# A change to a kernel

A Trainium2 kernel in raw Bass. Each change is traced through the code before it is run; then its result is given, and at the end why.

## The inputs

From the reference program:

~~~python
D_MODEL = 1024
BATCH = 1
SEQ = 256
DEPTH = 2
CHUNK = 64
Q_BLOCK = 128
A_HEADS = 8
A_HEAD_DIM = 64
A_WIDTH = A_HEADS * A_HEAD_DIM
IDX_HEADS = 8
IDX_DIM = 64
TOPK_MAX = 256
B_WIDTH = 512
B_GROUPS = 8
SHORT_CONV = 3
C_WIDTH = 512
POOL_WINDOWS = (2, 4, 8, 16)
C_GROUPS = len(POOL_WINDOWS)
C_GROUP_DIM = C_WIDTH // C_GROUPS
D_HEADS = 8
D_NOPE = 64
D_ROPE = 32
D_V = 64
Q_LORA = 384
KV_LORA = 256
ROPE_BASE = 10000.0
D_FF = 2816
FFN_CONV = 3
LN_EPS = 1e-5
RMS_EPS = 1e-6
DN_ALPHA = (2 * DEPTH) ** 0.25
DN_BETA = (8 * DEPTH) ** -0.25
NEG = -1e30
EVEN_SIZES = (A_WIDTH, A_WIDTH, A_WIDTH, IDX_HEADS * IDX_DIM, IDX_DIM, IDX_HEADS,
              B_WIDTH, B_WIDTH, B_WIDTH)
EVEN_IN = sum(EVEN_SIZES)
EVEN_OUT = A_WIDTH + B_WIDTH
ODD_SIZES = (C_WIDTH, Q_LORA, KV_LORA, D_ROPE)
ODD_IN = sum(ODD_SIZES)
ODD_OUT = C_WIDTH + D_HEADS * D_V
N_EVEN = (DEPTH + 1) // 2
N_ODD = DEPTH // 2
DEPTH_2 = 1
HEAD_DIM = 64
N_HEADS_SB = 8
N_HEADS_FOX = 8
N_HEADS_MOBA = 8
def setup_inputs(seed=0):
    out = dict(first_inputs(seed))
    for name, value in second_inputs(seed + 1).items():
        if name != "x":
            out[name + "_2"] = value
    return out
def setup_inputs(seed=0):
    import zlib
    import numpy as np
    out = dict(_drawn_inputs(seed))
    spreads = {}
    factors = {'ada_b': 3.943,
     'ln_mix_g': 3.239,
     'ln_mix_b': 2.726,
     'ln_ffn_g': 3.396,
     'ln_ffn_b': 3.044,
     'q_norm_g': 8.0,
     'w_uq': 3.067,
     'kv_norm_g': 8.0,
     'norm_mix_2': 4.403,
     'norm_mlp_2': 9.459,
     'norm_final_2': 7.376}
    for name, (base, spread) in spreads.items():
        noise = np.random.default_rng([zlib.crc32(name.encode()), seed]).standard_normal(out[name].shape)
        drawn = base * np.exp(spread * noise) if base else spread * noise
        out[name] = __import__('jax').numpy.asarray(drawn.astype(out[name].dtype))
    for name, factor in factors.items():
        out[name] = (out[name] * factor).astype(out[name].dtype)
    return out
~~~

## The kernel

This version passes the check below. Parts that the changes do not touch are left out, as marked.

~~~python
from contextlib import ExitStack
import numpy as np
import concourse.bass as bass
from concourse import mybir
ALU = mybir.AluOpType
ACT = mybir.ActivationFunctionType
AX = mybir.AxisListType
F32 = mybir.dt.float32
F32R = mybir.dt.float32r
P = 128
S = 256
TT = S // P
D = 1024
KD = D // P
DH = 64
HEADS = 8
CHUNK = 64
TOPK = S // 4
D_FF = 2816
NB_FF = D_FF // P
# ... lines 21 to 38 left out
UC = 256
CHUNKW = KD * UC
AC = 512
MOD_BLOCKS = 6 * D // AC
# ... lines 43 to 73 left out
DSA, MLA, FOX, MOBA = range(4)
ATT_SET = {DSA: 0, MLA: 0, FOX: 0, MOBA: 1}
def build(nc, W, consts, out):
# ... lines 77 to 83 left out
    G_QKV = {DSA: [unit("qkv", ev_in, UC * j, UC, KD) for j in range(6)]}
    G_CX = []
# ... lines 86 to 88 left out
    G_BG = [unit("bg", ev_in, 2120 + UC * j, UC, KD) for j in range(2)]
    G_EO = [unit("ev_out", W["ev_w_out"][0], UC * j, UC, KD) for j in range(4)]
# ... lines 91 to 98 left out
    FFN_G0 = [ffn_units(0, W["ffn_w_up"][0], NB_FF, D_FF)]
# ... lines 100 to 103 left out
    def head_unit(name, src, h0, nh, c0, nc_, nkt):
        units.append(dict(name=name, width=nkt * nh * nc_, n=nh * nc_, nh=nh, hc=nc_, h0=h0, c0=c0, nkt=nkt,
                          src=src, kind="heads"))
# ... lines 107 to 114 left out
    G_QKV[FOX] = [unit("qkv", w2in, 1536 + UC * j, UC, KD) for j in range(6)]
    G_QKV[MOBA] = [unit("qkv", w2in, 3080 + UC * j, UC, KD) for j in range(6)]
# ... lines 117 to 129 left out
    turns = {}
    used, filled = [0] * 8, [0] * 8
    def turn(name, bank):
        filled[bank] += name[0] != "pv" and not (name[0] == "acc" and name[2] == 3)
        turns[name] = (bank, used[bank], filled[bank])
# ... lines 135 to 142 stand in the diff
    turn("stage", 6)
    turn(("modc", 0, 0), 7)
# ... lines 145 to 151 left out
    for h in range(HEADS):
        turn(("idx", h), h % 3)
    turn("wi", 6)
    att_turns(DSA)
    for half in range(2):
        turn(("modr", 0, 0, half), half)
    turn(("modc", 0, 1), 7)
    for half in range(2):
        turn(("modr", 0, 1, half), 6 + half)
    ht_turns(1)
    ffn_turns(0)
    turn(("modc", 1, 0), 6)
    ht_turns(2)
    for w in range(2):
        for half in range(2):
# ... lines 167 to 181 left out
    for st in range(HEADS + 2):
# ... lines 183 to 191 left out
    with ctx:
        def sb(name, shape, dt=F32):
            return ctx.enter_context(nc.sbuf_tensor(name, shape, dt))
        def sem(name):
            return ctx.enter_context(nc.semaphore(name))
# ... lines 197 to 199 left out
        rawd = [sb(f"raw_down{i}", [P, D]) for i in range(2)]
        down = sb("down", [P, 2, 2, D], F32R)
        accg = sb("accg", [P, 6 * D])
# ... lines 203 to 209 stand in the diff
        ada1 = sb("ada1", [P, CHUNKW])
        cst = sb("consts", [P, N_CONST])
        work = sb("work", [P, 3072])
        grow = sb("gate_rows", [P, 2, D])
        cols = sb("cols", [P, 512])
        small = sb("small", [P, 256])
# ... lines 216 to 225 stand in the diff
            return att[:, a, 1024:2048].rearrange("p (b t) -> p b t", b=4)
        def vv(a):
            return att[:, a, 2048:3072].rearrange("p (t n) -> p t n", t=TT)
# ... lines 229 to 231 left out
        stage = [work[:, P * i:P * (i + 1)] for i in range(4)]
# ... lines 233 to 242 left out
        cond = cols[:, 440:448]
# ... lines 244 to 283 left out
        krT = att[:, 1, 512:768]
        sq_scr = att[:, 1, 768:768 + Q_LORA]
        latn = att[:, 1, 1152:1152 + 1280].rearrange("p (t n) -> p t n", t=TT)
# ... lines 287 to 310 stand in the diff
        cg_ready, yb_hi = sem("cg_ready"), sem("yb_hi")
        tap_done, gate_done, silu_done, prod_done, act_hi, act_lo = (sem(n) for n in (
            "tap_done", "gate_done", "silu_done", "prod_done", "act_hi", "act_lo"))
        lat_sq, lat_norm, lat_hi, lat_lo = sem("lat_sq"), sem("lat_norm"), sem("lat_hi"), sem("lat_lo")
        pool_ready, pool_hi, pool_lo, rot_ready, pool_zero = (sem(n) for n in (
            "pool_ready", "pool_hi", "pool_lo", "rot_ready", "pool_zero"))
        f_log, c_ready = sem("f_log"), sem("c_ready")
        z_ready, soft_log, w_ready = sem("z_ready"), sem("soft_log"), sem("w_ready")
        gate_ready, mix_ready, mix_hi = sem("gate_ready"), sem("mix_ready"), sem("mix_hi")
# ... lines 320 to 324 left out
        def full(eng, name):
            b, _, k = turns[name]
            eng.wait_ge(bank_full[b], k)
            return bank[b]
        def evacuated(eng, name):
            b, k, _ = turns[name]
            eng.wait_ge(bank_free[b], k + 1)
        def free(name):
            return bank_free[turns[name][0]]
        def unit_full(eng, g):
            eng.wait_ge(bank_full[4 + g % 2], g // 2 + 1)
            return bank[4 + g % 2]
        def unit_evacuated(eng, g):
            eng.wait_ge(bank_free[4 + g % 2], g // 2 + 1)
        def unit_free(g):
            return bank_free[4 + g % 2]
        class Chain:
            def __init__(self, eng, semaphore):
                self.eng, self.sem, self.base, self.k = eng, semaphore, 0, 0
            def mark(self, ins):
                self.k += 1
                ins.then_inc(self.sem, 1)
                return self.k
            def need(self, k):
                self.eng.wait_ge(self.sem, self.base + k)
# ... lines 350 to 358 left out
        for a, fill in ((FOX, G_QKV[MOBA]), (MOBA, G_QKVS)):
            halves = [(g, part) for g in fill for part in range(2)]
            FILL[a] = {st: [halves[st + 1]] for st in range(HEADS + 2)}
            FILL[a][0] = halves[:2]
# ... lines 363 to 373 stand in the diff
        STAGED = [(stage[0][0:12, :], rows(W["ev_conv_w"][0])), (stage[0][12:16, :], rows(W["pool_scale"])),
                  (stage[0][16:19, :], rows(W["q_norm_g"])), (stage[0][19:21, :], rows(W["kv_norm_g"])),
                  (stage[0][21:29, :], rows(W["norm_mix_2"])), (stage[0][29:37, :], rows(W["norm_mlp_2"])),
# ... lines 377 to 379 left out
                  (bfor, W["b_forget_2"].rearrange("a n -> n a"))]
        for layer in range(2):
            for part in range(2):
# ... lines 383 to 389 stand in the diff
            def load_unit(g):
                u, s = units[g], g % 2
                if g >= 2:
                    sp_.wait_ge(lo_up, g - 1)
                if u["kind"] == "pair":
                    dst = raw[s][:, :].rearrange("p (t a n) -> p t a n", t=KD, a=2)
                    for a in range(2):
                        src = u["src"][:, u["c0"][a]:u["c0"][a] + P].rearrange("(t p) n -> p t n", p=P)
                        sp_.dma_start(dst[:, :, a, :], src).then_inc(raw_in[s], 16)
                elif u["kind"] == "heads":
                    nkt, n = u["nkt"], u["n"]
                    for lo, hi in ((0, 1), (1, nkt)):
                        for t in range(lo, hi):
                            dst = raw[s][:, t * n:(t + 1) * n].rearrange("p (h c) -> p h c", h=u["nh"])
                            src = u["src"][t * P:(t + 1) * P, u["h0"]:u["h0"] + u["nh"], u["c0"]:u["c0"] + u["hc"]]
                            sp_.dma_start(dst, src).then_inc(raw_in[s], 16)
                else:
                    nkt, n = u["nkt"], u["n"]
                    dst = raw[s][:, 0:nkt * n].rearrange("p (t n) -> p t n", t=nkt)
                    src = u["src"][:, u["c0"]:u["c0"] + n].rearrange("(t p) n -> p t n", p=P)
# ... lines 410 to 448 stand in the diff
                sp_.wait_ge(lo_up, b + (g0 - 1))
                if u["kind"] == "pair":
                    dst = raw[s][:, :].rearrange("p (t a n) -> p t a n", t=KD, a=2)
                    for a in range(2):
                        src = u["src"][:, bass.ds(b * P + a * D_FF, P)].rearrange("(t p) n -> p t n", p=P)
                        sp_.dma_start(dst[:, :, a, :], src).then_inc(raw_in[s], 16)
                else:
                    dst = raw[s][:, 0:KD * P].rearrange("p (t n) -> p t n", t=KD)
                    for a in range(2):
                        src = u["src"][a * 512:(a + 1) * 512, bass.ds(b * P, P)].rearrange("(t p) n -> p t n", p=P)
                        sp_.dma_start(dst[:, 4 * a:4 * a + 4, :], src).then_inc(raw_in[s], 16)
            def load_down(f, b, k):
                d0 = FFN_D0[f]
                if not (isinstance(b, int) and d0 + b < 2):
                    sp_.wait_ge(lo_dn, b + (d0 - 1))
# ... lines 464 to 470 stand in the diff
                load_down(f, 0, 0)
                with sp_.Fori(1, FFN_NB[f] // 2) as i:
                    for k in range(2):
                        load_up(f, 2 * i + k, i, k)
                        load_down(f, 2 * i + (k - 1), 1 - k)
                load_down(f, FFN_NB[f] - 1, 1)
# ... lines 477 to 483 stand in the diff
                load_unit(g)
            evacuated(sp_, ("modr", 1, 1, 1))
            sp_.dma_start(pool_w, W["pool_w"][0].rearrange("g c d -> c g d")).then_inc(pw_in, 16)
# ... lines 487 to 492 left out
            for tt in range(TT):
                sp_.wait_ge(row_ready, 13 + tt)
                sp_.dma_start(out[0, P * tt:P * (tt + 1), :], xn[:, tt, :]).then_inc(out_done, 16)
            sp_.wait_ge(out_done, 16 * TT)
# ... lines 497 to 502 left out
        def _(pool):
            def lo_unit(g):
# ... lines 505 to 508 left out
                nc.gpsimd.tensor_tensor(ul[g % 2][:, 0:w], raw[g % 2][:, 0:w], uh[g % 2][:, 0:w].bitcast(F32),
                                        ALU.subtract).then_inc(lo_up, 1)
            def lo_down(d):
                pool.wait_ge(hi_dn, d + 1)
                s = d % 2
                nc.gpsimd.tensor_tensor(down[:, s, 1, :], rawd[s][:, :], down[:, s, 0, :].bitcast(F32),
                                        ALU.subtract).then_inc(lo_dn, 1)
            def power(n, src, w, eps):
                pool.wait_ge(var_ready, n + 1)
                nc.gpsimd.tensor_scalar(rstd[:, 0:w], src, eps, None, ALU.add).then_inc(pool_chain, 1)
# ... lines 519 to 529 stand in the diff
                lo_down(d0)
                def body(i, k):
# ... lines 532 to 534 left out
                    nc.gpsimd.tensor_tensor(ul[s][:, 0:w], raw[s][:, 0:w], uh[s][:, 0:w].bitcast(F32),
                                            ALU.subtract).then_inc(lo_up, 1)
                    pool.wait_ge(hi_dn, b + (d0 + 2))
                    nc.gpsimd.tensor_tensor(down[:, 1 - k, 1, :], rawd[1 - k][:, :], down[:, 1 - k, 0, :].bitcast(F32),
                                            ALU.subtract).then_inc(lo_dn, 1)
# ... lines 540 to 578 left out
        def _(act):
            link = Chain(act, act_chain)
            def hi_unit(g):
# ... lines 582 to 587 left out
                nc.scalar.activation(uh[s][:, 0:w], raw[s][:, 0:w], ACT.Copy).then_inc(hi_up, 1)
            def hi_down(d):
# ... lines 590 to 592 left out
                    act.wait_ge(down_done, d - 1)
                nc.scalar.activation(down[:, s, 0, :], rawd[s][:, :], ACT.Copy).then_inc(hi_dn, 1)
# ... lines 595 to 603 stand in the diff
                                     ).then_inc(unit_free(g), 1)
                hi_unit(g + 2)
# ... lines 606 to 618 left out
            def evac_pt(a, h):
# ... lines 620 to 622 left out
                nc.scalar.activation(PT[h % 2], b[:, 0:384], ACT.Copy).then_inc(free(("tr", a, h)), 1)
            def out_high(a, p):
                act.wait_ge(pv_done, att_count(a, 2 * p + 1))
                b = bank[turns["pv", a, p][0]]
                nc.scalar.activation(ATT_OUT[a][0][:, p, :], b[:, 0:256], ACT.Copy).then_inc(o_hi, 1)
# ... lines 628 to 643 left out
            def ffn(f):
                g0, d0, nb = FFN_G0[f], FFN_D0[f], FFN_NB[f]
                w = units[g0]["width"]
                half = units[g0]["kind"] == "pair"
                act0 = sum(FFN_NB[:f])
                hi_down(d0)
                def body(i, k, fixed):
                    b, s = 2 * i + k, (g0 + k) % 2
                    prod = bank[6][:, S * k:S * (k + 1)]
                    def act_high():
                        nc.scalar.activation(acth[k], prod, ACT.Copy).then_inc(act_hi, 1)
                    act.wait_ge(bank_full[4 + s], i + ((g0 + k) // 2 + 1))
                    if half:
                        cw = conv_w[f]
                        nc.scalar.activation(fv[k], bank[4 + s][:, 0:256], ACT.Copy,
                                             scale=cw[:, bass.ds(b + 2 * 44, 1)])
                        nc.scalar.activation(fg[k], bank[4 + s][:, 256:512], ACT.Copy,
                                             scale=cw[:, bass.ds(b + (2 * 44 + 22), 1)]).then_inc(tap_done, 1)
                    else:
                        nc.scalar.activation(fv[k], bank[4 + s][:, 0:256], ACT.Relu).then_inc(tap_done, 1)
# ... lines 664 to 667 left out
                    else:
                        act.wait_ge(raw_in[s], i * 32 + (raw_need[g0 + k] + 32))
                        nc.scalar.activation(uh[s][:, 0:w], raw[s][:, 0:w], ACT.Copy).then_inc(hi_up, 1)
                    if half:
                        act.wait_ge(gate_done, b + (act0 + 1))
                        if not (fixed and act0 + b == 0):
# ... lines 674 to 680 stand in the diff
                        act.wait_ge(prod_done, b + (act0 + 1))
                        act_high()
# ... lines 683 to 685 left out
                    else:
                        act.wait_ge(rawd_in[1 - k], i * 16 + (16 * ((d0 + k + 1) // 2) + 16))
                        act.wait_ge(down_done, b + d0)
                        nc.scalar.activation(down[:, 1 - k, 0, :], rawd[1 - k][:, :], ACT.Copy).then_inc(hi_dn, 1)
# ... lines 690 to 696 left out
            act.dma_start(stage_c, W["c"].rearrange("a (b n) -> (a b) n", n=P)).then_inc(c_in, 16)
            i0, i1 = CONST_AT["ident"]
            act.dma_start(cst[:, i0:i1], consts[:, i0:i1]).then_inc(c_in, 16)
            for dst, src in STAGED:
                act.dma_start(dst, src).then_inc(stage_in, 16)
# ... lines 702 to 705 left out
            nc.scalar.activation(cond, b[:, 0:KD], ACT.Exp, scale=-1.0).then_inc(cond_exp, 1)
# ... lines 707 to 725 left out
            def cg(i, g):
# ... lines 727 to 729 left out
                nc.scalar.activation(cgb[i % 2], b[:, 0:256], ACT.Copy).then_inc(cg_ready, 1)
# ... lines 731 to 733 left out
            def gated(g):
                act.wait_ge(bg_ready, g - G_BG[0] + 1)
# ... lines 736 to 744 left out
            act.wait_ge(row_ready, 2)
# ... lines 746 to 752 left out
            for g in G_Z:
                n = units[g]["n"]
                b = unit_full(act, g)
                nc.scalar.activation(zrow[:, :, at:at + n], b[:, 0:2 * n].rearrange("p (t n) -> p t n", t=TT),
                                     ACT.Copy).then_inc(unit_free(g), 1)
                hi_unit(g + 2)
# ... lines 759 to 765 stand in the diff
                act.wait_ge(lat_sq, 2 * tt + 1)
                nc.scalar.activation(sq_scr[:, 0:KV_LORA], zrow[:, tt, Q_LORA:Q_LORA + KV_LORA], ACT.Square,
# ... lines 768 to 771 left out
            for i, (k0, k1) in enumerate(((0, 2), (2, 4), (4, 5))):
                evacuated(act, f"latT{i}")
                n = k1 - k0
                nc.scalar.activation(lat_h[:, k0:k1, :], lat_f[:, 512 * (i % 2):512 * (i % 2) + 256 * n]
                                     .rearrange("p (k t) -> p k t", k=n), ACT.Copy).then_inc(lat_hi, 1)
# ... lines 777 to 786 left out
            nc.scalar.activation(krT, b[:, 0:256], ACT.Copy).then_inc(free("krT"), 1)
# ... lines 788 to 852 left out
        def _(pe):
            def begin(name):
                b, k, _ = turns[name]
                if k:
                    pe.wait_ge(bank_free[b], k)
                return bank[b]
            def done(ins, name):
                ins.then_inc(bank_full[turns[name][0]], 1)
# ... lines 861 to 869 left out
            def unit_cols(g, mh, ml, blocks=(0, P), ready=None, part=None):
# ... lines 871 to 873 left out
                for i, c in enumerate(blocks):
                    if part not in (None, i):
                        continue
                    for kt in range(nkt):
                        if ready and i == 0:
                            pe.wait_ge(*ready(kt))
# ... lines 880 to 884 left out
            def unit_rows(g, sth, stl, ready=None, order=None, part=None):
# ... lines 886 to 888 left out
                for tt in range(TT):
                    if part not in (None, tt):
                        continue
                    for i, kt in enumerate(order):
                        if ready and tt == 0:
                            pe.wait_ge(*ready(kt))
                        a, t = slice(kt * n, kt * n + n), slice(P * tt, P * (tt + 1))
                        mm = product(o[:, n * tt:n * (tt + 1)], sth[:, kt, t], stl[:, kt, t], uh[s][:, a], ul[s][:, a],
                                     i == 0, i == len(order) - 1)
# ... lines 898 to 904 stand in the diff
                    if ready is not None:
                        pe.wait_ge(row_ready, ready + tt)
                    for kt in range(KD):
# ... lines 908 to 911 left out
            def mod_columns(layer, parts):
                name = ("modc", layer, parts[0])
                o = begin(name)
                for i, part in enumerate(parts):
# ... lines 916 to 930 stand in the diff
            def score(a, h):
                o = begin(("score", a, h))
                p0, blk = DH * (h % 2), h // 2
                q, k = qT(ATT_SET[a])[p0:p0 + DH, blk, :], kT(ATT_SET[a])[p0:p0 + DH, blk, :]
                for tt, (c0, n) in enumerate(((0, P), (P, S))):
                    t = slice(P * tt, P * (tt + 1))
                    one = a in (DSA, MOBA)
                    mm = nc.tensor.matmul(o[:, c0:c0 + n], q[:, t], k[:, 0:n], start=True, stop=one)
                    if a == MLA:
                        r0 = D_ROPE * (h % 4)
                        mm = nc.tensor.matmul(o[:, c0:c0 + n], qrT[r0:r0 + D_ROPE, h // 4, t],
                                              krT[r0:r0 + D_ROPE, 0:n], start=False, stop=True,
                                              tile_position=(r0, 0))
                    if a == FOX:
                        mm = nc.tensor.matmul(o[:, c0:c0 + n], ident[0:8, h:h + 1].to_broadcast([8, P]),
                                              f_t[1][:, 0:n], start=False, stop=True)
                done(mm, ("score", a, h))
# ... lines 948 to 952 left out
            def weighted(a, h, t, set_):
# ... lines 954 to 956 left out
                nc.tensor.matmul(o[p0:p0 + DH, 0:S], v[:, 0, DH * h:DH * (h + 1)], t[:, 0:S], start=True, stop=False)
                nc.tensor.matmul(o[p0:p0 + DH, P:S], v[:, 1, DH * h:DH * (h + 1)], t[:, S:S + P],
# ... lines 959 to 967 stand in the diff
                        if st == 2:
                            for g in v_units:
# ... lines 970 to 977 left out
            def ffn(f):
# ... lines 979 to 981 left out
                def up(i, k, ready=None, fixed=False):
# ... lines 983 to 985 left out
                    for j, c in enumerate(range(0, n, P)):
                        for kt in range(KD):
                            if ready and j == 0:
                                pe.wait_ge(*ready(kt))
# ... lines 990 to 1016 left out
            pe.wait_ge(c_in, 32)
# ... lines 1018 to 1032 stand in the diff
            pe.wait_ge(wi_rows, 1)
            o = begin("wi")
# ... lines 1035 to 1186 left out
        def _(dve):
            link = Chain(dve, dve_chain)
            V = nc.vector
            def modulation_add(s, kt, q, acc, out_):
                w, dst = ada[s][:, AC * q:AC * (q + 1)], out_ if kt == KD - 1 else acc
                if kt == 0:
# ... lines 1193 to 1199 stand in the diff
                for q in range(KD // 2):
                    ins = modulation_add(s, KD // 2 * s + q, q, acc, accg[:, AC * block:AC * (block + 1)])
                    if q < KD // 2 - 1:
                        link(ins)
                ins.then_inc(ada_acc, 1)
            def mod_columns(layer, parts):
                name = ("modc", layer, parts[0])
                o = full(dve, name)
                for i, part in enumerate(parts):
                    sh, sc = (modT[:, layer, 16 * part + 8 * k:16 * part + 8 * k + 8] for k in range(2))
                    link(V.scalar_tensor_tensor(sc, o[:, 16 * i + 8:16 * i + 16], 1.0, sc, ALU.add, ALU.add))
                    ins = V.tensor_tensor(sh, o[:, 16 * i:16 * i + 8], sh, ALU.add)
                    if part != parts[-1]:
                        link(ins)
                ins.then_inc(free(name), 1)
                evacuated(dve, name)
            def mod_rows(layer, w):
                dve.wait_ge(grow_in, 32 if layer == 0 else 16 * (3 + w))
                for half in range(2):
                    name = ("modr", layer, w, half)
                    o, c = full(dve, name), slice(512 * half, 512 * (half + 1))
                    V.scalar_tensor_tensor(grow[:, w, c], o[:, :], 1.0, grow[:, w, c], ALU.add, ALU.add
                                           ).then_inc(free(name), 1)
# ... lines 1223 to 1242 stand in the diff
                link(V.bn_aggr(mv[:, tt, :], bnst[:, tt, 0:6 * chunks]))
            def layer_norm(n, rows):
# ... lines 1245 to 1254 left out
                for tt in range(TT):
                    V.scalar_tensor_tensor(x[:, tt, :], x[:, tt, :], rstd[:, tt:tt + 1], lnrow[:, 1, :],
                                           ALU.mult, ALU.add).then_inc(row_ready, 1)
                dve.wait_ge(row_ready, 2 * (rows + 1))
# ... lines 1259 to 1263 left out
            def rms_rows(n, scale):
                dve.wait_ge(rstd_ready, n + 1)
                for tt in range(TT):
                    V.tensor_scalar(xn[:, tt, :], x[:, tt, :], rstd[:, tt:tt + 1], scale, ALU.mult, ALU.mult
                                    ).then_inc(row_ready, 1)
# ... lines 1269 to 1334 left out
            def ffn(f):
                g0, d0, nb = FFN_G0[f], FFN_D0[f], FFN_NB[f]
                half = units[g0]["kind"] == "pair"
                act0 = sum(FFN_NB[:f])
                def body(i, k):
# ... lines 1340 to 1346 left out
                    def modulation(q):
# ... lines 1348 to 1350 left out
                        ins.then_inc(ada_acc, 1)
                    dve.wait_ge(tap_done, b + (act0 + 1))
                    if half:
                        gate = link.mark(tap(1, 1))
                        value = link.mark(tap(0, 1))
                        link.need(gate)
                        tap(1, 2).then_inc(gate_done, 1)
# ... lines 1358 to 1365 stand in the diff
                        V.tensor_tensor(prod, fv[k], prod, ALU.mult).then_inc(prod_done, 1)
                        if f == 0:
                            link.need(step)
                            step = modulation(1)
                    else:
                        V.tensor_tensor(prod, bank[4 + s][:, 0:S], fv[k], ALU.mult).then_inc(bank_free[4 + s], 1)
                    dve.wait_ge(act_hi, b + (act0 + 1))
                    V.tensor_tensor(actl[k], prod, acth[k].bitcast(F32), ALU.subtract).then_inc(act_lo, 1)
# ... lines 1374 to 1393 left out
                mark = gated(0) if f < 2 else None
                for j, (tt, i) in enumerate(chunks):
                    c, o = slice(512 * i, 512 * (i + 1)), bank[j]
                    if f < 2:
# ... lines 1398 to 1401 left out
                        mark = after
                    else:
# ... lines 1404 to 1407 left out
                        V.tensor_tensor(x[:, tt, c], x[:, tt, c], o[:, :], ALU.add).then_inc(free(("acc", f, j)), 1)
# ... lines 1409 to 1417 left out
            dve.wait_ge(cond_exp, 1)
            link(V.tensor_scalar(cond, cond, 1.0, None, ALU.add))
# ... lines 1420 to 1437 stand in the diff
                r = bank[turns["idx", h][0]]
                if h:
                    evacuated(dve, ("idx", h - 1))
                for tt, (c0, n) in enumerate(((0, P), (P, S))):
                    w, d, t = wi[:, 8 * tt + h:8 * tt + h + 1], idx[:, c0:c0 + n], r[:, c0:c0 + n]
                    if h == 0:
                        ins = V.tensor_scalar(d, t, w, None, ALU.mult)
# ... lines 1445 to 1452 stand in the diff
                d = idx[:, c0:c0 + n]
                link(V.tensor_tensor(d, d, C("chunk")[:, P:S] if tt == 0 else C("chunk"), ALU.add))
                for _ in range(TOPK // 8):
                    link(V.max(top8, d))
                    link(V.match_replace(d, top8, d, REMOVED))
# ... lines 1458 to 1464 stand in the diff
                p_ = o[:, S:2 * S]
                link(V.tensor_tensor(p_, p_, cgb[b % 2], ALU.mult))
                link(V.tensor_scalar(ybc[:, b, :], p_, ev_conv[:, 8 + b:9 + b], None, ALU.mult))
                for back in (1, 2):
                    w = ev_conv[:, 4 * (2 - back) + b:4 * (2 - back) + b + 1]
                    ins = V.scalar_tensor_tensor(ybc[:, b, back:S], p_[:, 0:S - back], w, ybc[:, b, back:S],
                                                 ALU.mult, ALU.add)
# ... lines 1472 to 1477 stand in the diff
                    i = g - G_BG[0]
                    o = unit_full(dve, g)[:, :].rearrange("p (k t) -> p k t", k=2)
                    V.tensor_tensor(o, o, ybc[:, 2 * i:2 * i + 2, :], ALU.mult).then_inc(bg_ready, 1)
# ... lines 1481 to 1494 stand in the diff
            h_columns(1, modT[:, 0, 24:32], modT[:, 0, 16:24])
            mod_rows(0, 1)
            ffn(0)
# ... lines 1498 to 1504 stand in the diff
            link(V.tensor_scalar(var[:, 0:2], sqs[:, 0:2], 1.0 / Q_LORA, RMS_EPS, ALU.mult, ALU.add))
            V.tensor_scalar(var[:, 2:4], sqs[:, 2:4], 1.0 / KV_LORA, RMS_EPS, ALU.mult, ALU.add).then_inc(var_ready, 1)
# ... lines 1507 to 1554 left out
            for gi, win in enumerate(WINDOWS):
                src, w, n = upad[:, gi, :], 1, 0
                while w < win:
                    dst = pp[n % 2]
                    link(V.tensor_tensor(dst[:, PAD:PAD + S], src[:, PAD:PAD + S], src[:, PAD - w:PAD + S - w], ALU.add))
                    src, w, n = dst, 2 * w, n + 1
# ... lines 1561 to 1675 left out
~~~

## The check

Each version is built for the chip and then run in the instruction-level simulator with its race detector on. The run must end, and the outputs must be finite and agree with the reference within bounds. A version can fail by a data race, a semaphore race, a deadlock, NaN or inf, wrong values, a read of memory that it has not written, or a refusal by the build. The simulator fills memory that was never written with NaN and refuses most reads of bytes that still belong to an earlier tile.

## Change 1, to the kernel above

~~~diff
--- before.py
+++ after.py
@@ -135,8 +135,8 @@
         used[bank] += 1
     def att_turns(a):
         for h in range(HEADS):
-            turn(("score", a, h), h % 3)
-            turn(("tr", a, h), h % 3)
+            turn(("score", a, h), h % 4)
+            turn(("tr", a, h), h % 4)
             if h % 2 == 0:
                 turn(("pv", a, h // 2), 6 + h // 2 % 2)
     turn("cond", 6)
@@ -203,7 +203,7 @@
         x = sb("x", [P, TT, D])
         hh = sb("h_hi", [P, KD, S], F32R)
         hl = sb("h_lo", [P, KD, S], F32R)
-        hf = sb("h_full", [P, 4 * S])
+        hf = sb("h_full", [P, KD, S])
         yh = sb("y_hi", [P, KD, S], F32R)
         yl = sb("y_lo", [P, KD, S], F32R)
         att = sb("att", [P, 2, 3072])
@@ -216,10 +216,11 @@
         def C(name):
             return cst[:, CONST_AT[name][0]:CONST_AT[name][1]]
         ident, ones = C("ident"), C("ones")
-        ada = [att[:, 1, 0:CHUNKW], ada1[:, :]]
+        ada = [att[:, 1, 0:CHUNKW], ada1[:, :], att[:, 0, 0:CHUNKW], accg[:, 4 * D:4 * D + CHUNKW]]
         kiT = att[:, 1, 2304:2560]
-        qiT = hf[:, :].rearrange("p (b t) -> p b t", b=4)
-        ybc = hf[:, :].rearrange("p (b t) -> p b t", b=4)
+        hff = hf[:, :, :].rearrange("p k t -> p (k t)")
+        qiT = hf[:, 0:4, :]
+        ybc = hf[:, 0:4, :]
         def qT(a):
             return att[:, a, 0:1024].rearrange("p (b t) -> p b t", b=4)
         def kT(a):
@@ -287,24 +288,26 @@
         downf = down[:, :, :, :].rearrange("p a b n -> p (a b n)")
         lat_h = downf[:, 0:1280].rearrange("p (k t) -> p k t", k=5)
         lat_l = downf[:, 1280:2560].rearrange("p (k t) -> p k t", k=5)
-        lat_f = hf[:, :]
+        lat_f = hff[:, 0:4 * S]
         gates = accg[:, :].rearrange("p (k t) -> p k t", k=24)
         o_h = [yh[:, 0:4, :], yh[:, 4:8, :], downf[:, 0:1024].rearrange("p (k t) -> p k t", k=4)]
         o_l = [yl[:, 0:4, :], yl[:, 4:8, :], downf[:, 1024:2048].rearrange("p (k t) -> p k t", k=4)]
-        f_t = [hf[0:8, 256 * i:256 * (i + 1)] for i in range(4)]
+        f_t = [hf[0:8, i, :] for i in range(4)]
         bank = [ctx.enter_context(nc.psum_tensor(f"bank{i}", [P, 512], F32)) for i in range(8)]
         bank_full = [sem(f"bank_full{i}") for i in range(8)]
         bank_free = [sem(f"bank_free{i}") for i in range(8)]
         raw_in = [sem(f"raw_in{i}") for i in range(2)]
         rawd_in = [sem(f"rawd_in{i}") for i in range(2)]
         ada_in = [sem(f"ada_in{i}") for i in range(2)]
+        mod_in = [sem(f"mod_in{i}") for i in range(4)]
         hi_up, lo_up, hi_dn, lo_dn = sem("hi_up"), sem("lo_up"), sem("hi_dn"), sem("lo_dn")
         down_done = sem("down_done")
         c_in, stage_in, const_in, x_in, ln_in, pw_in, grow_in, out_done = (sem(n) for n in (
             "c_in", "stage_in", "const_in", "x_in", "ln_in", "pool_w_in", "gate_rows_in", "out_done"))
         dve_chain, act_chain, pool_chain = sem("dve_chain"), sem("act_chain"), sem("pool_chain")
-        cond_exp, ada_acc = sem("cond_exp"), sem("ada_acc")
-        row_ready, h_hi, h_lo = sem("row_ready"), sem("h_hi"), sem("h_lo")
+        cond_exp, ada_acc, mod_done = sem("cond_exp"), sem("ada_acc"), sem("mod_done")
+        row_ready, h_hi = sem("row_ready"), sem("h_hi")
+        h_lo = [sem("h_lo_even"), sem("h_lo_odd")]
         var_ready, rstd_ready = sem("var_ready"), sem("rstd_ready")
         idx_relu, wi_rows, bg_ready = sem("idx_relu"), sem("wi_rows"), sem("bg_ready")
         max_ready, exp_done, pv_done, o_hi = (sem(n) for n in ("max_ready", "exp_done", "pv_done", "o_hi"))
@@ -363,11 +366,18 @@
             FILL[a][HEADS + 1] = halves[-2:]
         FILL["stick"] = {i: [(G_GATE[i], 0), (G_GATE[i], 1)] for i in range(10)}
         DONE = {a: {st: [g for g, part in fill if part == 1] for st, fill in f.items()} for a, f in FILL.items()}
-        ADA_FIRST = range(0, 8)
-        ADA_IDX = {1 + i: [8 + i] for i in range(6)}
-        ADA_TOP = [14, 15]
-        ADA_ATT = {2: [16], 9: [17]}
-        ADA_OUT = {0: [18, 19], 1: [20, 21], 2: [22], 3: [23]}
+        MOD_UNITS = 2 * D // UC
+        MOD_0 = 2 * (MOD_BLOCKS - MOD_UNITS * UC // AC)
+        SUM_FIRST = [0, 1]
+        SUM_IDX = {0: [2], 2: [3], 4: [4], 6: [5]}
+        SUM_TOP = [[6], [7]]
+        SUM_CONV = [[8], [9], [10], [11]]
+        SUM_OUT = [[12], [13], [14], [15]]
+        def half_at(a):
+            a += 2 * MOD_BLOCKS - MOD_0
+            return a // (2 * MOD_BLOCKS), a // 2 % MOD_BLOCKS, a % 2
+        def summed(eng, layer, j):
+            eng.wait_ge(ada_acc, 2 * MOD_BLOCKS * layer + 2 * j + 2 - (2 * MOD_BLOCKS - MOD_0))
         block = ctx.enter_context(nc.Block())
         def rows(a):
             return a.rearrange("a (b n) -> (a b) n", n=P)
@@ -383,7 +393,7 @@
                 r0, at = 24 * part, 37 + 32 * layer + 16 * part
                 STAGED.append((stage[0][at:at + 16, :], rows(W["ada_b"][layer:layer + 1, P * r0:P * (r0 + 16)])))
         def ada_half(a):
-            layer, j, half = a // (2 * MOD_BLOCKS), a // 2 % MOD_BLOCKS, a % 2
+            layer, j, half = half_at(a)
             return W["ada_w"][layer][AC * half:AC * (half + 1), AC * j:AC * (j + 1)].rearrange("(t p) n -> p t n", p=P)
         @block.sync
         def _(sp_):
@@ -410,39 +420,46 @@
                     m = nkt // 2
                     for a, b in ((0, m), (m, nkt)):
                         sp_.dma_start(dst[:, a:b, :], src[:, a:b, :]).then_inc(raw_in[s], 16)
+            def load_mod(e):
+                if e >= 4:
+                    sp_.wait_ge(mod_done, e - 3)
+                sp_.dma_start(ada[e % 4].rearrange("p (t n) -> p t n", t=KD),
+                              W["ada_w"][0][:, UC * e:UC * (e + 1)].rearrange("(t p) n -> p t n", p=P)
+                              ).then_inc(mod_in[e % 4], 16)
             def load_ada(a):
                 s = a % 2
                 if a >= 2:
                     sp_.wait_ge(ada_acc, a - 1)
+                else:
+                    sp_.wait_ge(mod_done, 5 + a)
                 sp_.dma_start(ada[s].rearrange("p (t n) -> p t n", t=KD // 2), ada_half(a)).then_inc(ada_in[s], 16)
-            for a in range(2):
+            for e in range(5):
+                load_mod(e)
+            sp_.dma_start(x[:, :, :], W["x"][0].rearrange("(t p) n -> p t n", p=P)).then_inc(x_in, 16)
+            for e in range(5, 7):
+                load_mod(e)
+            load_unit(0)
+            load_mod(7)
+            load_unit(1)
+            for a in SUM_FIRST:
                 load_ada(a)
-            sp_.dma_start(x[:, :, :], W["x"][0].rearrange("(t p) n -> p t n", p=P)).then_inc(x_in, 16)
-            for a in range(2, 6):
-                load_ada(a)
-            load_unit(0)
-            for a in range(6, 8):
-                load_ada(a)
-            for g in range(1, G_QKV[DSA][2]):
+            for g in range(2, G_QKV[DSA][2]):
                 load_unit(g)
             for h in range(HEADS):
-                for a in ADA_IDX.get(h, []):
-                    load_ada(a)
                 if h % 2 == 0:
                     load_unit(G_QKV[DSA][2 + h // 2])
-            for a in ADA_TOP:
-                load_ada(a)
-            for g in G_CX + G_BG:
+                for a in SUM_IDX.get(h, []):
+                    load_ada(a)
+            for i, g in enumerate(G_CX + G_BG):
                 load_unit(g)
-            for st in range(HEADS + 2):
-                for a in ADA_ATT.get(st, []):
+                for a in (SUM_TOP + SUM_CONV)[i]:
                     load_ada(a)
-                for g in DONE[DSA].get(st, []):
-                    load_unit(g + 2)
-            for j, g in enumerate(G_EO):
-                for a in ADA_OUT[j]:
+            for g, halves in zip(G_EO, SUM_OUT):
+                load_unit(g)
+                for a in halves:
                     load_ada(a)
-                load_unit(g + 2)
+            for k in range(2):
+                load_unit(FFN_G0[0] + k)
             def load_up(f, b, i, k):
                 g0 = FFN_G0[f]
                 s, u = (g0 + k) % 2, units[g0]
@@ -464,7 +481,7 @@
                 sp_.dma_start(rawd[k][:, :], FFN_DOWN[f][bass.ds(b * P, P), :]).then_inc(rawd_in[k], 16)
             def load_all_ffn(f):
                 if f == 0:
-                    load_ada(2 * MOD_BLOCKS)
+                    load_ada(MOD_0)
                 else:
                     for k in range(2):
                         load_up(f, k, 0, k)
@@ -477,7 +494,7 @@
             load_all_ffn(0)
             for g in G_Z[:2]:
                 load_unit(g)
-            load_ada(4 * MOD_BLOCKS - 1)
+            load_ada(MOD_0 + 2 * MOD_BLOCKS - 1)
             for g in G_Z[2:] + G_U:
                 load_unit(g)
             for g in G_QN:
@@ -519,11 +536,11 @@
                 pool.wait_ge(pool_chain, n + 2)
                 nc.gpsimd.tensor_tensor(rstd[:, 0:w], rstd[:, 0:w], half_neg[:, 0:w], ALU.pow).then_inc(rstd_ready, 1)
             def h_low(n):
-                for q in range(4):
+                for q in (0, 2):
                     pool.wait_ge(h_hi, 4 * n + q + 1)
-                    nc.gpsimd.tensor_tensor(hl[:, 2 * q:2 * q + 2, :],
-                                            hf[:, 512 * (q % 2):512 * (q % 2) + 512].rearrange("p (k t) -> p k t", k=2),
-                                            hh[:, 2 * q:2 * q + 2, :].bitcast(F32), ALU.subtract).then_inc(h_lo, 1)
+                    k = slice(2 * q, 2 * q + 2)
+                    nc.gpsimd.tensor_tensor(hl[:, k, :], hf[:, k, :], hh[:, k, :].bitcast(F32), ALU.subtract
+                                            ).then_inc(h_lo[0], 1)
             def ffn(f):
                 g0, d0, nb = FFN_G0[f], FFN_D0[f], FFN_NB[f]
                 w = units[g0]["width"]
@@ -595,9 +612,8 @@
             def h_high(n):
                 for q in range(4):
                     evacuated(act, ("ht", n, q))
-                    nc.scalar.activation(hh[:, 2 * q:2 * q + 2, :],
-                                         hf[:, 512 * (q % 2):512 * (q % 2) + 512].rearrange("p (k t) -> p k t", k=2),
-                                         ACT.Copy).then_inc(h_hi, 1)
+                    k = slice(2 * q, 2 * q + 2)
+                    nc.scalar.activation(hh[:, k, :], hf[:, k, :], ACT.Copy).then_inc(h_hi, 1)
             def evac(g, dst, scale=1.0):
                 b = unit_full(act, g)
                 nc.scalar.activation(dst, b[:, :].rearrange("p (k t) -> p k t", k=2), ACT.Copy, scale=scale
@@ -674,7 +690,7 @@
                             act.wait_ge(act_lo, b + act0)
                         nc.scalar.activation(prod, fg[k], ACT.Silu).then_inc(silu_done, 1)
                         if f == 0:
-                            act.wait_ge(ada_acc, b + 2 * MOD_BLOCKS)
+                            act.wait_ge(ada_acc, b + MOD_0)
                             act.dma_start(ada[1 - k].rearrange("p (t n) -> p t n", t=KD // 2),
                                           W["ada_w"][1][AC * (1 - k):AC * (2 - k), bass.ds(i * AC + AC * k, AC)]
                                           .rearrange("(t p) n -> p t n", p=P)).then_inc(ada_in[1 - k], 16)
@@ -759,7 +775,7 @@
                 at += n
             for g in G_Z[1:]:
                 unit_evacuated(act, g)
-            act.wait_ge(ada_acc, 4 * MOD_BLOCKS - 1)
+            act.wait_ge(ada_acc, MOD_0 + 2 * MOD_BLOCKS - 1)
             for tt in range(TT):
                 nc.scalar.activation(sq_scr, zrow[:, tt, 0:Q_LORA], ACT.Square, accum_out=sqs[:, tt:tt + 1]
                                      ).then_inc(lat_sq, 1)
@@ -898,7 +914,7 @@
                 if part != 0:
                     mm.then_inc(bank_full[4 + s], 1)
             def h_ready(n):
-                return lambda kt: (h_lo, 4 * n + kt // 2 + 1)
+                return lambda kt: (h_lo[kt // 2 % 2], 2 * n + kt // 4 + 1)
             def transpose_rows(n, src, ready=None):
                 o = [begin(("ht", n, q)) for q in range(4)]
                 for tt in range(TT):
@@ -916,15 +932,28 @@
                     for j in range(16):
                         block = 6 * part + j // 4
                         if j % 4 == 0:
-                            pe.wait_ge(ada_acc, 2 * (MOD_BLOCKS * layer + block) + 2)
+                            summed(pe, layer, block)
                         c = AC * block + P * (j % 4)
                         mm = nc.tensor.matmul(o[:, 16 * i + j:16 * i + j + 1], accg[:, c:c + P], ones[:, 0:1],
                                               start=True, stop=True)
                 done(mm, name)
+            def mod_unit(e):
+                o = begin(("modc", 0, 0)) if e == 0 else bank[turns["modc", 0, 0][0]]
+                pe.wait_ge(mod_in[e % 4], 16 * (e // 4 + 1))
+                for i in range(UC // P):
+                    j = UC // P * e + i
+                    for kt in range(KD):
+                        a = slice(UC * kt + P * i, UC * kt + P * (i + 1))
+                        mm = nc.tensor.matmul(o[:, j:j + 1], ada[e % 4][:, a], cond[:, kt:kt + 1],
+                                              start=kt == 0, stop=kt == KD - 1)
+                if e == MOD_UNITS - 1:
+                    done(mm, ("modc", 0, 0))
+                else:
+                    mm.then_inc(mod_done, 1)
             def mod_rows(layer, w):
                 for half in range(2):
                     block = 6 * w + 4 + half
-                    pe.wait_ge(ada_acc, 2 * (MOD_BLOCKS * layer + block) + 2)
+                    summed(pe, layer, block)
                     o = begin(("modr", layer, w, half))
                     mm = nc.tensor.matmul(o[:, :], ones, accg[:, AC * block:AC * (block + 1)], start=True, stop=True)
                     done(mm, ("modr", layer, w, half))
@@ -959,9 +988,10 @@
                                  start=False, stop=True).then_inc(pv_done, 1)
             def attention(a, filler, v_units):
                 score(a, 0)
+                score(a, 1)
                 for st in range(HEADS + 2):
-                    if st + 1 < HEADS:
-                        score(a, st + 1)
+                    if st + 2 < HEADS:
+                        score(a, st + 2)
                     if 1 <= st <= HEADS:
                         transpose_p(a, st - 1)
                     if st >= 2:
@@ -1018,15 +1048,20 @@
             o = begin("cond")
             mm = nc.tensor.transpose(o[:, 0:KD], stage_c, ident[0:KD, 0:KD])
             done(mm, "cond")
+            evacuated(pe, "cond")
+            for e in range(5):
+                mod_unit(e)
             pe.wait_ge(stage_in, 16 * len(STAGED))
             o = begin("stage")
             for i, n in enumerate((PCOLS, P, P, 8)):
                 mm = nc.tensor.transpose(o[:, P * i:P * i + n], stage[i][0:n, :], ident[0:n, 0:n])
             done(mm, "stage")
+            mod_unit(5)
             pe.wait_ge(const_in, 16)
             pe.wait_ge(x_in, 16)
             transpose_rows(0, x)
-            mod_columns(0, (0,))
+            for e in range(6, MOD_UNITS):
+                mod_unit(e)
             for g in G_QI:
                 unit_cols(g, hh, hl, ready=h_ready(0))
             unit_cols(G_KI, hh, hl, blocks=(64, 0))
@@ -1193,7 +1228,7 @@
                     return V.tensor_scalar(dst, w, cond[:, 0:1], None, ALU.mult)
                 return V.scalar_tensor_tensor(dst, w, cond[:, kt:kt + 1], acc, ALU.mult, ALU.add)
             def modulation_half(a, acc):
-                s, block = a % 2, a // 2 % MOD_BLOCKS
+                s, block = a % 2, half_at(a)[1]
                 dve.wait_ge(ada_in[s], 16 * (a // 2 + 1))
                 if a:
                     dve.wait_ge(ada_acc, a)
@@ -1223,20 +1258,28 @@
                 for half in range(2):
                     evacuated(dve, ("modr", layer, w, half))
             def h_columns(n, scale, shift):
-                for q in range(4):
+                def whole(q):
                     o = full(dve, ("ht", n, q))
-                    if q >= 2:
-                        dve.wait_ge(h_lo, 4 * n + q - 1)
                     for i in range(2):
-                        kt, dst = 2 * q + i, hf[:, 512 * (q % 2) + S * i:512 * (q % 2) + S * (i + 1)]
+                        kt = 2 * q + i
+                        dst, src = hf[:, kt, :], o[:, S * i:S * (i + 1)]
                         if shift is None:
-                            ins = V.tensor_scalar(dst, o[:, S * i:S * (i + 1)], scale[:, kt:kt + 1], None, ALU.mult)
+                            ins = V.tensor_scalar(dst, src, scale[:, kt:kt + 1], None, ALU.mult)
                         else:
-                            ins = V.tensor_scalar(dst, o[:, S * i:S * (i + 1)], scale[:, kt:kt + 1], shift[:, kt:kt + 1],
-                                                  ALU.mult, ALU.add)
+                            ins = V.tensor_scalar(dst, src, scale[:, kt:kt + 1], shift[:, kt:kt + 1], ALU.mult, ALU.add)
                         if i == 0:
-                            link(ins)
+                            link.mark(ins)
                     ins.then_inc(free(("ht", n, q)), 1)
+                def low(q):
+                    dve.wait_ge(h_hi, 4 * n + q + 1)
+                    k = slice(2 * q, 2 * q + 2)
+                    V.tensor_tensor(hl[:, k, :], hf[:, k, :], hh[:, k, :].bitcast(F32), ALU.subtract
+                                    ).then_inc(h_lo[1], 1)
+                for q in range(3):
+                    whole(q)
+                low(1)
+                whole(3)
+                low(3)
             def chunk_statistics(tt, i, n):
                 return V.bn_stats(bnst[:, tt, 6 * i:6 * i + 6], x[:, tt, n * i:n * (i + 1)])
             def aggregate(tt, chunks):
@@ -1358,8 +1401,8 @@
                         link.need(value)
                         tap(0, 2).then_inc(bank_free[4 + s], 1)
                         if f == 0:
-                            dve.wait_ge(ada_in[k], i * 16 + 16 * (MOD_BLOCKS + 1))
-                            dve.wait_ge(ada_acc, b + 2 * MOD_BLOCKS)
+                            dve.wait_ge(ada_in[k], i * 16 + 16 * (MOD_0 // 2 + 1))
+                            dve.wait_ge(ada_acc, b + MOD_0)
                             step = modulation(0)
                         dve.wait_ge(silu_done, b + (act0 + 1))
                         dve.wait_ge(bank_free[4 + s], i + ((g0 + k) // 2 + 1))
@@ -1420,18 +1463,17 @@
             link(V.reciprocal(cond, cond))
             V.tensor_tensor(cond, bank[turns["cond"][0]][:, 0:KD], cond, ALU.mult).then_inc(free("cond"), 1)
             evacuated(dve, "cond")
-            for a in ADA_FIRST[:4]:
-                modulation_half(a, bank[5][:, :])
             o = full(dve, "stage")
             link(V.tensor_copy(cols[:, 0:PCOLS], o[:, 0:PCOLS]))
             link(V.tensor_copy(conv_w[0][:, 0:P], o[:, P:2 * P]))
             link(V.tensor_copy(conv_w[1][:, 0:P], o[:, 2 * P:3 * P]))
             link(V.tensor_copy(conv_w[0][:, P:132], o[:, 3 * P:3 * P + 4]))
             V.tensor_copy(conv_w[1][:, P:132], o[:, 3 * P + 4:3 * P + 8]).then_inc(free("stage"), 1)
-            for a in ADA_FIRST[4:]:
-                modulation_half(a, bank[5][:, :])
+            evacuated(dve, "stage")
             mod_columns(0, (0,))
             h_columns(0, modT[:, 0, 8:16], modT[:, 0, 0:8])
+            for a in SUM_FIRST:
+                modulation_half(a, bank[7][:, :])
             evacuated(dve, "wi")
             for h in range(HEADS):
                 dve.wait_ge(idx_relu, h + 1)
@@ -1445,8 +1487,8 @@
                     else:
                         ins = V.scalar_tensor_tensor(d, t, w, d, ALU.mult, ALU.add)
                 ins.then_inc(free(("idx", h)), 1)
-                for a in ADA_IDX.get(h, []):
-                    modulation_half(a, bank[3][:, :])
+                for a in SUM_IDX.get(h, []):
+                    modulation_half(a, bank[7][:, :])
             evacuated(dve, ("idx", HEADS - 1))
             dve.wait_ge(const_in, 16)
             for tt, (c0, n) in enumerate(((0, P), (P, S))):
@@ -1458,7 +1500,8 @@
                 m = distm[:, c0:c0 + n]
                 link(V.tensor_scalar(m, d, REMOVED / 1.5, BIG, ALU.is_gt, ALU.mult))
                 link(V.tensor_tensor(m, m, C("dist_chunk")[:, P:S] if tt == 0 else C("dist_chunk"), ALU.add))
-                modulation_half(ADA_TOP[tt], bank[3][:, :])
+                for a in SUM_TOP[tt]:
+                    modulation_half(a, bank[7][:, :])
             for b, g in enumerate(G_CX):
                 o = unit_full(dve, g)
                 dve.wait_ge(cg_ready, b + 1)
@@ -1472,6 +1515,8 @@
                     if back == 1:
                         link(ins)
                 ins.then_inc(unit_free(g), 1)
+                for a in SUM_CONV[b]:
+                    modulation_half(a, bank[7][:, :])
             unit_evacuated(dve, G_CX[-1])
             def dsa_between(st):
                 for g in DONE[DSA].get(st, []):
@@ -1481,14 +1526,12 @@
                     dve.wait_ge(yb_hi, i + 1)
                     V.tensor_tensor(yl[:, 4 + 2 * i:6 + 2 * i, :], o, yh[:, 4 + 2 * i:6 + 2 * i, :].bitcast(F32),
                                     ALU.subtract).then_inc(unit_free(g), 1)
-                for a in ADA_ATT.get(st, []):
-                    modulation_half(a, bank[3][:, :])
             attention(DSA, dsa_between)
             mod_rows(0, 0)
             dve.wait_ge(x_in, 16)
             def later_modulation(j):
-                for a in ADA_OUT[j]:
-                    modulation_half(a, bank[3][:, :])
+                for a in SUM_OUT[j]:
+                    modulation_half(a, bank[7][:, :])
             mixer_residual(G_EO, 0, later_modulation)
             layer_norm(0, 0)
             mod_columns(0, (1,))
@@ -1498,7 +1541,7 @@
             layer_norm(1, 1)
             mod_columns(1, (0, 1))
             h_columns(2, modT[:, 1, 8:16], modT[:, 1, 0:8])
-            for a in (46, 47):
+            for a in range(MOD_0 + NB_FF, MOD_0 + 2 * MOD_BLOCKS):
                 modulation_half(a, bank[7][:, :])
             mod_rows(1, 0)
             dve.wait_ge(lat_sq, 4)
~~~

### Trace

1. Inventory.
- `att_turns`: score/tr banks go `h % 3` to `h % 4`.
- `hf` is widened to [P, KD, S], and its views are redone.
- `ada` gains two slots, over `att[:, 0]` and `accg` columns 4096..6143.
- New semaphores are `mod_in[4]` and `mod_done`; `h_lo` is split in two.
- ADA_* lists become SUM_*, with `MOD_0`, `half_at` and `summed`.
- SP gets `load_mod` and a new load order.
- Pool `h_low` keeps q 0 and 2; DVE takes q 1 and 3.
- PE gets `mod_unit`, and scores run two ahead.
- DVE scratch moves from banks 5 and 3 to bank 7.
- FFN and later thresholds are rebased on `MOD_0`.

2. Constants. MOD_BLOCKS = 12, MOD_UNITS = 2048/256 = 8, MOD_0 = 2*(12-4) = 16. `half_at(0)` adds 8: layer 0, block 4, half 0. `half_at(15)` is block 11, half 1; `half_at(16)` is layer 1, block 0. Blocks 0..3 are exactly the 2048 columns that `mod_unit` covers. `summed(0, 4)` waits 2 and `summed(0, 11)` waits 16; `summed(1, 0)` waits 18, which is halves 16 and 17. All agree.

3. `mod_unit` values. Column j = 2e+i sums `ada[:, 256*kt + 128*i ...]` against `cond[:, kt]`. DVE reads `o[:, 0:8]` as shift and `o[:, 8:16]` as scale, so 16 columns fit. Each column finishes before the next `start`, so clearing the bank's bits harms no open sum. Operands are fp32 in SBUF and the output is bank 7. `evacuated(pe, "cond")` precedes the first read of `cond`.

4. Slot reuse. `load_mod(4)` waits mod_done 1, and `load_mod(7)` waits 4, when unit 3 is finished. `load_ada(0)` waits 5 (unit 4, slot 0) and `load_ada(1)` waits 6 (unit 5, slot 1). Slot 2 lies under attention set 0, first filled from units that PE issues after unit 7. Slot 3 lies under accg blocks 8..11. DVE first writes block 8 at half 8, after `full(dve, ("modc", 0, 0))`, which unit 7 raises.

5. Does SP deadlock? Its order is mods 0..4, x, mods 5 and 6, unit 0, mod 7, unit 1, halves 0 and 1. PE does 0..4, stage, 5, the x transposes, then 6 and 7; x is already requested. `load_ada(4)` waits 3, which is half 2 after index head 0. `load_ada(6)` waits 5, half 4 after head 4. `load_ada(10)` waits 9, half 8 after CX[0], already loaded. `load_ada(12)` and `(13)` wait 11 and 12, both before DVE attention. Unit order is unchanged: CX, BG, EO, FFN. No cycle appears.

6. FFN. In trip b = 0 ACT waits 16 and loads slot 1, layer 1 block 0 half 1, which is a = 17. In trip 1 it loads a = 18 into slot 0. DVE waits ada_in 16*9 = 144, and a = 16 is the ninth load of slot 0. The last trip, b = 21, sums 37 and loads 38. SP loads 39 after ada_acc 38, DVE runs 38 and 39, and ACT waits 39. Consistent.

7. `h_columns`. PE kt 0,1 wait even 2n+1; 2,3 wait odd 2n+1; 4,5 even 2n+2; 6,7 odd 2n+2. Producers give two of each per n. `low(1)` waits h_hi 4n+2, raised by ACT after it read the quarter, so DVE's own write is finished too. The first column uses `link.mark` with no wait. ACT then relies on the second column's increment, and the engine is strict FIFO. Each quarter has its own hf range, so the removed wait on h_lo protected a reuse that no longer exists. Later aliases `qiT` and `ybc` follow units whose matmuls waited for every h_lo.

8. Attention. Bank h%4 sees score h at st = h-2, transpose at st = h+1, then score h+4 at st = h+2. That is the turn order. At st = 2, score 4 on bank 0 waits for the evacuation of tr 0, transposed at st = 1. No cycle. Head 2's operands are now read at st 0; the waits before attention are left out.

9. Space. `hf` grows 4096 bytes per partition. `N_CONST` and several allocations are left out, so no total can be formed.

10. Bank 7 as DVE scratch before attention. Halves 0..11 run after `evacuated` of modc(0,0). The pv turns on bank 7 need probabilities that come from DVE maxima issued after half 11. Ordered.

11. Bank 7 in the output phase. `later_modulation(j)` runs halves 12..15 with `bank[7][:, :]`, while `turn(("modc", 0, 1), 7)` stays on bank 7. Do PE's writes wait for the scratch to finish? `mod_columns(0, (1,))` reads blocks 6..9. Its strongest wait is summed(0, 9) = 18+2-8 = 12, so halves 0..11 suffice. `begin` counts only bank_free[7], raised by named turns; the pv turns satisfy it, since scratch has no turn. So nothing in `mod_columns` itself orders PE against halves 12..15. Formerly the scratch was bank 3, so the same slack was harmless.

12. Can PE get there early? Output units alternate banks 4 and 5. Unit 3 needs only unit 1 evacuated, and its load precedes `load_ada(15)`. DVE still owes halves 14 and 15. If PE issues `mod_columns(0, (1,))` straight after the output units, it writes bank 7 columns during the DVE sums: PSUM_COLLISION conditions per the Trainium skill's PSUM page. If it comes after `transpose_rows(1, ...)` with its row_ready wait, layer_norm follows half 15 on DVE and closes it. That PE order is left out. The turns list puts modc(0,1) and modr(0,1) before ht(1), yet the printed start lists modc(0,0) early while PE transposes first, so the list does not prove it.

13. modr(0,1,1), also on bank 7, waits summed(0, 11) = 16, so it is ordered. modc(1,0) sits on bank 6, clear of the bank 7 sums of FFN; that placement would suit a `mod_columns` that PE issues before the transposes.

14. Weighing. Counts, slots and loads all agree. The one open hazard is bank 7 between halves 12..15 and modc(0,1), guarded by 12 where 16 would be required. It depends on an unseen order, but placing the columns in PE's idle time before the norm is the natural one. The forecast leans to a data race on bank 7, with a pass close behind.

Verdict before the run: it fails with a data race (chance of passing: 46 in 100).

### Result

The version failed with a data race.

~~~text
PsumBankConflict: PSUM bank conflict (core 0): PE WRITE(bank7) and the earlier DVE READ(bank7) both use PSUM bank 7, partitions 0-31, and nothing orders them: the earlier instruction is DVE instruction #232 and engine PE is only synchronized with DVE instructions through #218.
Prior Instruction I-7922 : DVE TensorScalarPtr wait:S[dve_chain]>=136 out=[dt.float32@accg_set+5632:[[6144, 128], [1, 512]]] in=[dt.float32@ada1_set+1536:[[2048, 128], [1, 512]], dt.float32@cols_set+447:[[512, 128], [1, 1]], dt.float32@bank7_set:[[512, 128], [1, 512]]] op0=AluOpType.mult reverse0=False op1=AluOpType.add reverse1=False apply_transpose=False is_tensor_scalar_addr=False is_scalar_tensor_tensor=True is_tensor_tensor_scan=False negate_second_output=False  update:S[ada_acc]++1
Current Instruction I-3369 :  PE Matmult wait:S[ada_acc]>=6 out=[dt.float32@bank7_set:[[512, 128], [1, 1]]] in=[dt.float32@consts_set+128:[[1920, 128], [1, 1]], dt.float32@accg_set+3072:[[6144, 128], [1, 128]]] start_tensor_calc=True stop_tensor_calc=True tile_size=(128, 128) tile_position=(0, 0) 
~~~

## Trying a fix

Steps 11 and 12 found this: the DVE read is half 15 (accg 5632, block 11), the PE write `mod_columns(0, (1,))` on block 6 (3072), waiting `ada_acc>=6`. `turn(("modc", 0, 1), 7)` must leave scratch bank 7; bank 6, like `modc(1, 0)`, needs no extra wait.

~~~diff
--- before.py
+++ after.py
@@ -156,5 +156,5 @@
     for half in range(2):
         turn(("modr", 0, 0, half), half)
-    turn(("modc", 0, 1), 7)
+    turn(("modc", 0, 1), 6)
     for half in range(2):
         turn(("modr", 0, 1, half), 6 + half)
~~~

Halves 12 to 15 keep bank 7, and the columns go to bank 6, whose named turns order them after attention and before `modr(0, 1, 0)`. `modr(0, 1, 1)` stays safe by its wait for 16. Counts follow from `turn`, and space is unchanged. An untracked user of bank 6 in left-out lines, or a later hidden fault, is the remaining risk; a pass is likely. Chance of passing: 83 in 100.

The patched version passed the check.

The pass confirms that leaving bank 7 removes the reported conflict and that the check meets no later fault; the patched version was not run on a chip. The patch cures the fault by separating column writes from scratch, and takes back no part of the change. The try's "must leave" is too strong: a wait on PE for `ada_acc` 16 before these columns would also order them behind half 15, though that was not run. With the patch, in `begin`, `modr(0, 1, 0)` now queues behind `modc(0, 1)` on bank 6, as `modr(0, 1, 1)` did on bank 7.

## Why change 1 failed

The deciding rule is the Trainium skill's, on its PSUM page: two engines on the same bank and quadrant must be ordered, whatever columns they touch. Before the change, `later_modulation` summed in `bank[3]`, so this column turn shared no bank with it.

A chip is exposed too: overlap raises `PSUM_COLLISION` and mostly gives wrong reads. Even without exact overlap, PE can overwrite partial sums. That harm was not run.

The trace in hindsight. The forecast was right. Step 11 decided it, finding the bank, the missing turn and a wait that stops at 12. Step 12 left PE's order open because those lines are left out; the message settles that this matmul was not ordered behind half 15.

Step 12 is false in "the printed start lists modc(0,0) early while PE transposes first": in the changed kernel `mod_unit(0)` to `mod_unit(5)` stand before `transpose_rows(0, x)`, so that example fails. The caution itself stands: the list has `stage` before `modc(0, 0)`, and PE issues `mod_unit(0)` to `mod_unit(4)` before the stage transposes.

Step 13's "clear of the bank 7 sums of FFN" rests partly on left-out lines; of layer 1's sums, the printed lines put halves 38 and 39 on bank 7. Step 4 is false in "DVE first writes block 8 at half 8": `dst` is `out_` only for `kt == KD - 1`, so half 8 writes only the scratch and `accg` block 8 is first written at the end of half 9. Its conclusion stands, since that is later still. Step 9's total stayed open; the build refused neither the failing version nor the patched version.

To carry over. When a change moves uncounted PSUM scratch to another bank, list every other engine's access to that bank in the same quadrants, earlier and later, and check that a wait orders each of them against the scratch accesses; a wait for an instruction's inputs alone need not do so.
